# A change to a kernel

A Trainium2 kernel in raw Bass. Each change is traced through the code before it is run; then its result is given, and at the end why.

## The inputs

From the reference program:

~~~python
D_MODEL = 1024
BATCH = 1
SEQ = 256
DEPTH = 1
EPS = 1e-5
ROPE_THETA = 10000.0
GLA_HEADS = 4
GLA_DK = 64
GLA_DV = 128
GLA_GATE_RANK = 16
GLA_GATE_TEMP = 16.0
GLA_CHUNK = 64
GLA_QK = GLA_HEADS * GLA_DK
GLA_V = GLA_HEADS * GLA_DV
DIL_PAIRS = ((128, 1), (512, 4), (2048, 16))
DIL_GROUPS = 3
DIL_HEADS = 4
DIL_HEAD_DIM = 128
DIL_BLOCK = 128
DIL_W = DIL_GROUPS * DIL_HEADS * DIL_HEAD_DIM
DIL_OUT = DIL_HEADS * DIL_HEAD_DIM
N_BRANCHES = 2
MEM_LEN = 256
XATTN_HEADS = 4
XATTN_HEAD_DIM = 128
N_EXPERTS = 32
TOP_K = 4
D_FF = D_MODEL
SWIGLU_ALPHA = 1.702
SWIGLU_LIMIT = 7.0
MOE_BLOCK = 256
IN_SIZES = (GLA_QK, GLA_QK, GLA_V, GLA_V, GLA_GATE_RANK, DIL_W, DIL_W, DIL_W)
D_IN = 2 * GLA_QK + 2 * GLA_V + GLA_GATE_RANK + 3 * DIL_W
kernel_name = "hybrid_gla_dilated_moe_block"
~~~

The reference program's inputs, by name, type and shape:

~~~text
x: float32 [1, 256, 1024]
mem: float32 [1, 256, 1024]
positions: int32 [1, 256]
norm1_g: float32 [1, 1024]
w_in: float32 [1, 1024, 6160]
w_gla_a2: float32 [1, 16, 256]
b_gla_a2: float32 [1, 256]
gla_norm_g: float32 [1, 512]
w_branch_gla: float32 [1, 512, 1024]
w_branch_dil: float32 [1, 512, 1024]
w_branch_gate: float32 [1, 1024, 2048]
b_branch_gate: float32 [1, 2048]
w_mix_out: float32 [1, 1024, 1024]
norm2_g: float32 [1, 1024]
mem_norm_g: float32 [1, 1024]
w_xq: float32 [1, 1024, 512]
w_xkv: float32 [1, 1024, 1024]
w_xo: float32 [1, 512, 1024]
norm3_g: float32 [1, 1024]
w_router: float32 [1, 1024, 32]
b_router: float32 [1, 32]
w_gate: float32 [1, 32, 1024, 1024]
b_gate: float32 [1, 32, 1024]
w_up: float32 [1, 32, 1024, 1024]
b_up: float32 [1, 32, 1024]
w_down: float32 [1, 32, 1024, 1024]
b_down: float32 [1, 32, 1024]
final_norm_g: float32 [1024]
~~~

## The kernel

This version passes the check below. Parts that the changes do not touch are left out, as marked.

~~~python
from collections import namedtuple
from contextlib import ExitStack
import numpy as np
import concourse.bass as bass
from concourse import mybir
F32 = mybir.dt.float32
F16 = mybir.dt.float16
I32 = mybir.dt.int32
U32 = mybir.dt.uint32
ALU = mybir.AluOpType
ACT = mybir.ActivationFunctionType
AX = mybir.AxisListType.X
P = 128
T = 256
TT = T // P
D = 1024
C = D // P
# ... lines 18 to 28 left out
SLOTS = 64
EG = 4
# ... lines 31 to 33 left out
ROUNDS = T // SLOTS
# ... lines 35 to 43 left out
UNIT = 2048
NSLOT = 8
WIDE = 2 * UNIT
# ... lines 47 to 54 left out
HALF = UNIT
# ... lines 56 to 62 left out
for _h in range(0, NH, 2):
# ... lines 64 to 66 left out
    FILLS += [f"pt{_h + _i}{g}" for _i in range(2) for g in range(NG)]
# ... lines 68 to 73 left out
FILLS += ["f_T0", "f_T1", "rt", "f_T2", "f_T3", "rl0", "rl1", "pos", "all"]
SUMS = [f"acc{t}{n}" for t in range(TT) for n in range(2)]
FILLS += SUMS
assert len(set(FILLS)) == len(FILLS)
# ... lines 78 to 81 left out
_N = _TURNED.index("f_T0")
BANK = {f: 4 + SUMS.index(f) if f in SUMS else i % BANKS if i < _N else (i - _N + 2) % 4 for i, f in enumerate(_TURNED)}
BANK["q_g1"] = BANKS - 1
TURN = {f: sum(BANK[e] == BANK[f] for e in FILLS[:i]) for i, f in enumerate(FILLS)}
USES = [sum(BANK[f] == b for f in FILLS) for b in range(BANKS)]
ExpertSems = namedtuple("ExpertSems", [
    "sel_ready", "selG_ready", "gathered", "xg_act", "xg_dve", "selT_full", "selT_act", "selT_dve", "h_full", "hs_act",
    "hs_dve", "T_full", "g_ready", "sg_ready", "act_ready", "y_full", "y_ready", "moe_chain", "lin_chain", "gu_used",
    "gu_half", "dn_used", "group_done", "late_ld"])
def _program(nc, A, out):
    ctx = ExitStack()
    with ctx:
        def sb(name, shape, dt=F32):
            return ctx.enter_context(nc.sbuf_tensor(name, shape, dt))
        def sem(name):
            return ctx.enter_context(nc.semaphore(name))
        ring = sb("ring", [P, NSLOT * WIDE])
        h = sb("h", [P, TT, D])
        reg_a = sb("reg_a", [P, C * T])
        reg_m = sb("reg_m", [P, C * T])
        reg_t = sb("reg_t", [P, C * T])
        reg_g = sb("reg_g", [P, 2 * C * T])
# ... lines 104 to 108 left out
        iota_s = sb("iota_s", [P, SLOTS])
        bT = sb("bT", [P, 2, C, E])
        g3 = sb("g3", [P, C])
        route = sb("route", [P, 3, TT, E])
        st = sb("st", [P, 64])
        nook = sb("nook", [P, UNIT // 2])
# ... lines 115 to 117 left out
        def region(r, at, *shape):
            n = int(np.prod(shape))
            v = r[:, at:at + n]
            if len(shape) == 1:
                return v
            names = "abcdef"[:len(shape)]
            return v.rearrange(f"p ({' '.join(names)}) -> p {' '.join(names)}",
                               **{k: s for k, s in zip(names[1:], shape[1:])})
        tri16, tri_s, ones = (region(nook, i * P, P) for i in range(3))
        w_rt = region(nook, 384, C, E)
        b_rt, fold = region(nook, 640, E), region(nook, 672, E)
        vT = region(nook, 704, 44)
        ssq = region(nook, 748, 4, TT, 4)
        slot = [region(ring, s * WIDE, WIDE) for s in range(NSLOT)]
# ... lines 132 to 136 left out
        S = region(ring, at + 11264, 2, 9 * P)
# ... lines 138 to 147 left out
               .rearrange("p (k n) -> p k n", k=2) for i in range(EARLY)]
        def parts(r, at, chunks):
            return r[:, at:at + chunks * T].bitcast(F16).rearrange("p (k c t) -> p k c t", k=2, c=chunks)
        def paired(u):
            return cut[u % EARLY].rearrange("p k (i c n) -> p k i c n", i=2, c=C)
# ... lines 153 to 159 stand in the diff
        memT = parts(reg_t, 0, C)
        hs = region(reg_t, 0, C, P)
        rtp = region(reg_t, 0, T)
        y = region(reg_t, 1024, 512)
        sel = reg_t[:, 1536:1536 + EG * SLOTS].bitcast(F16).rearrange("p (t n) -> p t n", t=TT)
        xn = region(reg_g, 0, TT, D)
        alr = region(reg_g, 2048, T)
        w2 = region(reg_g, 2304, T)
        trig = region(reg_g, 2688, 3, T)
        lnz = region(reg_g, 3456, TT, T)
        gates = region(reg_g, 0, 2 * C, T)
# ... lines 171 to 177 stand in the diff
        g_sb, sg_sb, l_sb = (region(flat_masks, i * 4 * SLOTS, 4, SLOTS) for i in range(3))
        ogT = parts(reg_o, 0, 4)
        odT = parts(reg_o, 1024, 4)
        oxT = parts(reg_t, 0, 4)
        actT = region(reg_l, 2048, C, SLOTS)
        gateT = region(reg_l, 2560, T)
        extra = (reg_g[:, WIDE // 2:], h[:].rearrange("p t d -> p (t d)"))
# ... lines 185 to 209 left out
        pt = [ctx.enter_context(nc.psum_tensor(f"bank{b}", [P, 512], F32)) for b in range(4)]
        sums = [ctx.enter_context(nc.psum_tensor(f"sums{t}", [P, D], F32)) for t in range(TT)]
        pt += [sums[t][:, n * 512:(n + 1) * 512] for t in range(TT) for n in range(2)]
# ... lines 213 to 217 left out
        f_high, f_low = sem("f_high"), sem("f_low")
# ... lines 219 to 236 left out
        fin_gain, gT_full, gT_done = sem("fin_gain"), sem("gT_full"), sem("gT_done")
        acc_full, fin_ss, fin_ready, stored = sem("acc_full"), sem("fin_ss"), sem("fin_ready"), sem("stored")
        fin_last = sem("fin_last")
        def expert_sems(prefix):
            names = ("sel_ready", "selG_ready", "gathered", "xg_act", "xg_dve", "selT_full", "selT_act", "selT_dve",
# ... lines 242 to 244 left out
            return ExpertSems(late_ld=[sem(f"{prefix}late_ld{s}") for s in range(NSLOT)], **z)
        first_round, more_rounds = expert_sems("a_"), expert_sems("b_")
        def take(eng, name):
            eng.wait_ge(full[BANK[name]], TURN[name] + 1)
            return pt[BANK[name]]
# ... lines 250 to 258 left out
        def bc(ap, n):
            return ap.unsqueeze(2).to_broadcast([ap.shape[0], ap.shape[1], n])
# ... lines 261 to 265 left out
        ORDER = [(0, 0), (1, 0), (0, 1), (1, 1), (2, 0), (2, 1)]
        UPE = len(ORDER)
        SPARE, EXTRA, ANNEX = 2, 8, 14
        HOMES = (SPARE, EXTRA, ANNEX)
        PART = UPE * (EG - 1) + 2
        nook_ld = [sem(f"nook_ld{i}") for i in range(2)]
        FIRST_PIECES = {v: 2 for v in range(NSLOT, NSLOT + UPE)}
        LAST_PIECES = {UPE * (EG - 1) + i: n for i, n in enumerate((2, 2, 2, 2, 2, 4))}
        LAST_PIECES.update({UPE * (EG - 2) + i: 2 for i in (4, 5)})
        SINGLY = UPE * (EG - 2)
        per_group = UPE * EG
# ... lines 277 to 280 left out
        piece_ld = {k: once[i] if i < len(once) else (sem(f"piece_ld{k[0]}_{k[1]}"), 0)
                    for i, k in enumerate(counted)}
        def piece_done(v, i):
            done, already = piece_ld[v, i]
            return done, already + 16
        KINDS = ["first"] + ["steady"] * (HELD_AT - 1) + ["held"] + ["later"] * (GROUPS - HELD_AT - 2) + ["last"]
        assert len(KINDS) == GROUPS
        RING = [v for v in range(per_group) if v not in HOMES]
        assert max(HOMES) < per_group - NSLOT
        def is_held(kind, v):
            return kind == "held" and v in HOMES
        def shift_of(kind, v):
            return sum(u < v for u in HOMES) if kind == "held" else len(HOMES) if kind in ("later", "last") else 0
        def slot_of(kind, v):
            return (v - shift_of(kind, v) + FIRST_SLOT) % NSLOT
        def wide(kind, v):
            if v % 2 or kind in ("first", "more") or is_held(kind, v) or is_held(kind, v + 1) \
                    or (kind == "held" and v == PART) \
                    or (kind == "last" and v >= SINGLY):
                return False
            return slot_of(kind, v) + 1 < NSLOT
        def before(kind, v):
            at = (RING.index(v) if kind == "held" else v) - NSLOT
            return RING[at] if kind == "held" and at >= 0 else at
        ARRIVES, PER_GROUP, landed = {}, {}, [0] * NSLOT
        for n, kind in enumerate(KINDS):
            start = list(landed)
            for v in range(per_group):
                s = slot_of(kind, v)
                if is_held(kind, v) or (kind == "last" and v in LAST_PIECES):
# ... lines 311 to 313 left out
                else:
                    landed[s] += 16 * (FIRST_PIECES.get(v, 1) if kind == "first" else 1)
                ARRIVES.setdefault((kind, v), (s, landed[s], n))
            PER_GROUP[kind] = [b - a for a, b in zip(start, landed)]
        def arrival(kind, v, k):
            if kind == "more":
                s = slot_of(kind, v)
                return more_rounds.late_ld[s], k * (16 * per_group // NSLOT) + 16 * (v // NSLOT + 1)
            s, count, n = ARRIVES[kind, v]
            if kind in ("steady", "later"):
                count = k * PER_GROUP[kind][s] + (count - n * PER_GROUP[kind][s])
            return first_round.late_ld[s], count
        block = ctx.enter_context(nc.Block())
        def expert_groups(eng, body, before_rounds=None, before_round=None, after_rounds=None):
            body(0, 0, first_round, "first")
            with eng.Fori(1, HELD_AT) as n:
                body(n, n, first_round, "steady")
            body(HELD_AT, HELD_AT, first_round, "held")
            with eng.Fori(HELD_AT + 1, ROUNDS_AT) as n:
                body(n, n, first_round, "later")
# ... lines 334 to 346 left out
            with eng.Fori(ROUNDS_AT, GROUPS - 1) as n:
                body(n, n, first_round, "later")
            body(GROUPS - 1, GROUPS - 1, first_round, "last")
        @block.sync
        def _(sp):
            xt_src = A["x"][0].rearrange("(t p) d -> p t d", p=P)
            for t in range(TT):
                sp.dma_start(h[:, t, :], xt_src[:, t, :]).then_inc(ld_x[t], 16)
            def columns(v, e, o, n):
                m, q = ORDER[v % UPE]
# ... lines 357 to 359 left out
            def load_pair(kind, v, e):
                s = slot_of(kind, v)
                sp.dma_start(ring[:, s * WIDE:(s + 2) * WIDE], columns(v, e, 0, 2 * WIDE).rearrange("e p n -> p (e n)"))\
                    .then_inc(first_round.late_ld[s], 16)
            def load(kind, v, e, piece=0, count=1):
                s = slot_of(kind, v)
                done = (more_rounds if kind == "more" else first_round).late_ld[s]
                n = WIDE // count
                o = piece * n
                if kind == "last" and v in LAST_PIECES:
                    done, _ = piece_done(v, piece)
                sp.dma_start(slot[s][:, o:o + n], columns(v, e, o, n).rearrange("e p n -> p (e n)")).then_inc(done, 16)
            def held(v, home, o, n, done):
                e = HELD_AT * EG + v // UPE
                sp.dma_start(home, columns(v, e, o, n).rearrange("e p n -> p (e n)")).then_inc(done, 16)
            def unit_left(v, e0, z):
                m, q = ORDER[v % UPE]
                e = v // UPE
                if m < 2:
                    sp.wait_ge((z.gu_half, z.h_full)[m], 2 * e0 + (2 * e + q + 1))
                else:
                    sp.wait_ge((z.dn_used, z.y_full)[q], e0 + (e + 1))
            def dense_left(i):
                u = max(u for u in range(len(HALVES)) if u % EARLY == i % EARLY)
                if i < EARLY:
                    sp.wait_ge(w_low, u + 1)
                else:
                    take(sp, LAST_FILL[HALVES[u]])
            first = [0]
            def first_unit():
                v = first[0]
                i = slot_of("first", v) - 1
                if v == 0:
                    take(sp, "pv1")
# ... lines 394 to 396 left out
                load("first", v, v // UPE)
                first[0] += 1
            def extra_half(i):
                n = WIDE // 2
                held(EXTRA, extra[i], i * n, n, extra_ld[i])
            for u, name in enumerate(HALVES):
                if u >= EARLY:
                    sp.wait_ge(w_low, u - EARLY + 1)
                o = 0
                if u == 0:
                    o = AHEAD
                    sp.dma_start(raw[0][:, 0:o], A["w_dense"][0, :, 0:o]).then_inc(ld_ahead, 16)
                sp.dma_start(raw[u % EARLY][:, o:], A["w_dense"][u, :, o:]).then_inc(half_ld[u % EARLY], 16)
                if u % 2 == 0 and u // 2 - EARLY in range(ANNEX_PIECES):
                    n = WIDE // ANNEX_PIECES
                    o = (u // 2 - EARLY) * n
                    held(ANNEX, annex[:, o:o + n], o, n, annex_ld)
                if name == "xo0":
                    take(sp, "bd3")
                    held(SPARE, spare[:, 0:WIDE // 2], 0, WIDE // 2, spare_ld)
                if u >= HALVES.index("gla1") and (u - HALVES.index("gla1")) % 2 == 0 and first[0] < NSLOT - EARLY:
                    first_unit()
            per = UPE * EG
            first_unit()
            take(sp, "xs3")
            held(SPARE, spare[:, WIDE // 2:], WIDE // 2, WIDE // 2, spare_ld)
            take(sp, "xt1")
            held(PART, nooks[0], 0, UNIT // 2, nook_ld[0])
            take(sp, "xpv1")
# ... lines 426 to 431 stand in the diff
            for name in SUMS:
                emptied(sp, name)
            extra_half(1)
            def reused(v, chunks, done, count):
                for piece, (used, at) in enumerate(((first_round.gu_used, chunks), (done, count))):
                    sp.wait_ge(used, at)
                    load("first", v, v // UPE, piece, FIRST_PIECES[v])
            reused(8, 1, first_round.gu_half, 1)
            reused(9, 2, first_round.h_full, 1)
            reused(10, 3, first_round.gu_half, 2)
            reused(11, 4, first_round.h_full, 2)
            reused(12, 5, first_round.dn_used, 1)
            reused(13, 6, first_round.y_full, 1)
            for v in range(14, per):
                unit_left(v - NSLOT, 0, first_round)
                load("first", v, v // UPE)
            def body(n, kind):
                def slot_left(v):
                    unit_left(before(kind, v), n * EG, first_round)
                for v in range(per):
                    if is_held(kind, v):
                        continue
                    if wide(kind, v):
                        slot_left(v)
                        slot_left(v + 1)
                        load_pair(kind, v, n * EG + v // UPE)
                    elif not (v % 2 and wide(kind, v - 1)):
# ... lines 459 to 465 stand in the diff
            with sp.Fori(1, HELD_AT) as n:
                body(n, "steady")
            body(HELD_AT, "held")
            with sp.Fori(HELD_AT + 1, ROUNDS_AT) as n:
                body(n, "later")
            sp.wait_ge(over_ready, 1)
            more = sp.value_load(over[0:1, 0:1], min_val=0, max_val=1)
            with sp.If(more > 0):
                with sp.Fori(0, ROUNDS - 1) as r:
                    with sp.Fori(0, GROUPS) as n:
                        sp.wait_ge(more_rounds.group_done, r * GROUPS + n + 1)
                        for v in range(per):
                            if v >= NSLOT:
                                unit_left(v - NSLOT, (r * GROUPS + n) * EG, more_rounds)
                            load("more", v, n * EG + v // UPE)
                sp.wait_ge(more_rounds.group_done, (ROUNDS - 1) * GROUPS + 1)
                sp.nop()
            with sp.Fori(ROUNDS_AT, GROUPS - 1) as n:
                body(n, "later")
            body(GROUPS - 1, "last")
            for t in range(TT):
                sp.wait_ge(fin_last, t + 1)
                sp.dma_start(out[0, t * P:(t + 1) * P, 512:], out_sb[:, t, 512:]).then_inc(stored, 16)
            sp.wait_ge(stored, 16 * 2 * TT)
        @block.gpsimd
        def _(pool):
# ... lines 492 to 514 left out
            pool.iota(iota_s[:], pattern=[[1, SLOTS]], base=1, channel_multiplier=0,
# ... lines 516 to 522 left out
            pool.dma_start(g3[:], A["norm3_g"]).then_inc(ld_route, 16)
# ... lines 524 to 537 left out
            pool.wait_ge(first_round.h_full, 2 * (EG * HELD_AT + SPARE // UPE) + 2)
# ... lines 539 to 544 left out
        def _(act):
            link = chain(act, act_chain)
            act.dma_start(vT[:], A["vecs"]).then_inc(ld_vecs, 16)
            def copy(dst, src):
                return act.activation(dst, src, ACT.Copy)
            def unscaled(dst, src):
                return act.activation(dst, src, ACT.Copy, scale=1 / WS)
# ... lines 552 to 554 left out
            def cut_ahead(name, ahead=2):
                while halves[0] < min(HALVES.index(name) + ahead + 1, len(HALVES)):
# ... lines 557 to 561 left out
                    act.activation(cut[u % EARLY][:, 0, :], raw[u % EARLY], ACT.Copy, scale=WS).then_inc(w_high, 1)
            def high(dst, src, scale):
                act.activation(dst, src, ACT.Copy, scale=scale).then_inc(x_high, 1)
# ... lines 565 to 568 left out
            def squares(norm, src, junk, t, part, n):
                act.activation(junk[:, t, part * n:(part + 1) * n], src[:, t, part * n:(part + 1) * n], ACT.Square,
                               accum_out=ssq[:, norm, t, part:part + 1]).then_inc(norm_ss, 1)
# ... lines 572 to 575 left out
            act.activation(cut[0][:, 0, 0:AHEAD], raw[0][:, 0:AHEAD], ACT.Copy, scale=WS).then_inc(ahead_act, 1)
# ... lines 577 to 583 left out
            act.activation(w_alr16[:, 0], w_alr, ACT.Copy, scale=WS).then_inc(alr_cut, 1)
# ... lines 585 to 594 left out
            act.activation(alr, b[:, 0:T], ACT.Identity, scale=1 / WS, bias=ident[:, 0:1]).then_inc(free_bank("alr"), 1)
# ... lines 596 to 601 left out
            for a in range(2):
                cut_ahead(f"r_g{a}")
                b = take(act, f"r_g{a}")
                act.activation(sr[:, :, a * 256:(a + 1) * 256], two_tiles(b), ACT.Tanh, scale=0.5 / WS)\
# ... lines 606 to 613 left out
            link(act.activation(lnz, lnz, ACT.Exp, scale=-1.0))
# ... lines 615 to 622 left out
            for fc in range(2):
                for t in range(TT):
                    if not (fc and t):
                        cut_ahead(f"k_d{fc}{t}")
                    for i in range(NSUB):
# ... lines 628 to 630 left out
                        act.activation(kS[:, fc, t, i, 0:(i + 1) * SUB], B[:, fc, t * P:t * P + (i + 1) * SUB],
                                       ACT.Exp, scale=-1.0, bias=B[:, fc, a0 + SUB // 2:a0 + SUB // 2 + 1])
                act.activation(kX[:, fc, :], B[:, fc, 0:P], ACT.Exp, scale=-1.0, bias=B[:, fc, P - 1:P])
# ... lines 634 to 653 left out
            def softmax_exp(hd):
                act.wait_ge(s_ready, hd + 1)
                for t, (c0, c1) in enumerate(((0, 3 * P), (3 * P, 9 * P))):
                    act.activation(S[:, hd % 2, c0:c1], S[:, hd % 2, c0:c1], ACT.Exp, scale=ATT_SCALE,
                                   bias=st[:, 36 + 2 * (hd % 2) + t:37 + 2 * (hd % 2) + t],
                                   accum_out=st[:, 40 + 2 * (hd % 2) + t:41 + 2 * (hd % 2) + t]).then_inc(s_exp, 1)
            def probs_T(hd):
                for g in range(NG):
                    b = take(act, f"pt{hd}{g}")
                    copy(PT[:, hd % 2, g, 0, :], b[:, 0:3 * P]).then_inc(p_high, 1)
            def branch_gates(q):
                cut_ahead(f"eg{q}")
                b = take(act, f"eg{q}")
                for i in range(2):
                    c = 2 * q + i
                    ins = act.activation(gates[:, c, :], b[:, i * T:(i + 1) * T], ACT.Tanh, scale=0.5 / WS,
# ... lines 670 to 728 left out
            def x_exp(hd):
                act.wait_ge(xs_max, hd + 1)
                b = pt[BANK[f"xs{hd}"]]
                for t in range(TT):
                    act.activation(xP[:, hd, t, :], b[:, t * M:(t + 1) * M], ACT.Exp, scale=ATT_SCALE,
# ... lines 734 to 755 left out
            def routed_T(q):
                b = take(act, f"f_T{q}")
                for i in range(2):
                    c = 2 * q + i
                    ins = act.activation(fT[:, c, :], b[:, i * T:(i + 1) * T], ACT.Copy, scale=g3[:, c:c + 1])
# ... lines 761 to 773 left out
            for part in range(2):
                cc = slice(4 * part, 4 * part + 4)
                for t in range(TT):
                    act.activation(f16[:, 0, t, cc], h[:, t, :].rearrange("p (c n) -> p c n", c=C)[:, cc], ACT.Copy,
                                   scale=st[:, 6 + t:7 + t]).then_inc(f_high, 1)
# ... lines 779 to 784 left out
            b = take(act, "all")
            act.activation(totals, b[:, 0:E], ACT.Relu, scale=0.5 / SLOTS, bias=neg_half[:, 0:1],
                           accum_out=st[:, 60:61]).then_inc(free_bank("all"), 1)
            residual(1, 0)
# ... lines 789 to 801 stand in the diff
                        copy(gateT[0:E, :], pt[3][0:E, 0:T]).then_inc(gT_done, 1)
                    act.wait_ge(z.h_full, k * 2 * EG + (2 * j + 1))
                    copy(hs[:, 0:4].rearrange("p c q -> p (c q)"), pt[0][:]).then_inc(z.hs_act, 1)
                    if j == 0:
                        act.wait_ge(z.selT_full, 2 * k + 1)
                        copy(selT[:, 0:2].rearrange("p e t s -> p (e t s)"), pt[2][:]).then_inc(z.selT_act, 1)
                    for i in range(2):
# ... lines 809 to 814 stand in the diff
            for t in range(TT):
                act.wait_ge(acc_full, 2 * t + 2)
                if t:
                    act.wait_ge(fin_gain, 1)
                act.activation(xn[:, t, :], sums[t][:], ACT.Square, accum_out=st[:, 56 + t:57 + t]).then_inc(fin_ss, 1)
            for t in range(TT):
# ... lines 821 to 823 left out
                act.activation(o, o, ACT.Copy, scale=st[:, 56 + t:57 + t]).then_inc(fin_ready, 1)
# ... lines 825 to 828 left out
        def _(dve):
# ... lines 830 to 838 left out
            def cut_ahead(name, ahead=2):
                while halves[0] < min(HALVES.index(name) + ahead + 1, len(HALVES)):
# ... lines 841 to 845 left out
            def low(dst, src, scale, hi):
                highs[0] += 1
                dve.wait_ge(x_high, highs[0])
                return dve.scalar_tensor_tensor(dst, src, scale, hi, ALU.mult, ALU.subtract)
# ... lines 850 to 870 left out
            def x_squares(t):
                dve.wait_ge(ld_x[t], 16)
                link(dve.tensor_tensor_reduce(out=xn[:, t, D // 2:], in0=h[:, t, D // 2:], in1=h[:, t, D // 2:], scale=1.0,
# ... lines 874 to 939 left out
            def rotary(name, dst, before):
                if before:
                    emptied(dve, before)
# ... lines 943 to 952 left out
            before = None
            for g in range(NG):
                for a in range(2):
                    rotary(f"q_d{g}{a}", qr[:, 2 * g + a], before)
                    before = f"q_d{g}{a}"
# ... lines 958 to 976 left out
            def rotary_keys(g, before):
                for a in range(2):
                    rotary(f"k_d{g}{a}", kr[:, 2 * g + a], before)
                    before = f"k_d{g}{a}"
                return before
            before = rotary_keys(0, before)
            before = rotary_keys(1, before)
# ... lines 984 to 1029 left out
            def scores(hd):
# ... lines 1031 to 1043 left out
                dve.tensor_tensor_reduce(out=S[:, i, 7 * P:9 * P], in0=b[:, 0:2 * P], in1=maskf[:, 4 * P:6 * P],
                                         scale=1.0, scalar=-3e38, op0=ALU.add, op1=ALU.max,
# ... lines 1046 to 1057 left out
            def probs_T(hd):
                for g in range(NG):
                    b = take(dve, f"pt{hd}{g}")
                    dve.wait_ge(p_high, NG * hd + g + 1)
                    dve.tensor_tensor(PT[:, hd % 2, g, 1, :], b[:, 0:3 * P], PT[:, hd % 2, g, 0, :], ALU.subtract)\
                        .then_inc(free_bank(f"pt{hd}{g}"), 1)
# ... lines 1064 to 1150 left out
            def routed_T(q):
                b = take(dve, f"f_T{q}")
                dve.tensor_tensor(fT[:, 2 * q:2 * q + 2, :], b[:].rearrange("p (a b) -> p a b", a=2),
                                  bc(g3[:, 2 * q:2 * q + 2], T), ALU.mult).then_inc(free_bank(f"f_T{q}"), 1)
# ... lines 1155 to 1162 left out
            def f_low_part(part, t):
                cc = slice(4 * part, 4 * part + 4)
                dve.wait_ge(f_high, TT * part + t + 1)
                hh = h[:, t, :].rearrange("p (c n) -> p c n", c=C)
                dve.scalar_tensor_tensor(f16[:, 1, t, cc], hh[:, cc], st[:, 6 + t:7 + t], f16[:, 0, t, cc],
                                         ALU.mult, ALU.subtract).then_inc(f_low, 1)
# ... lines 1169 to 1200 left out
            def gates_and_lows():
# ... lines 1202 to 1207 left out
                dve.tensor_tensor(gate, gate, bc(st[:, 54:56], E), ALU.mult).then_inc(gate_ready, 1)
            def body(n, k, z, kind):
                first, last = kind == "first", kind == "last"
# ... lines 1211 to 1215 left out
                for t in range(TT):
                    ins = dve.tensor_tensor(sel[:, t, :].rearrange("p (e s) -> p e s", e=EG),
                                            bc(place[:, t, bass.ds(n * EG, EG)], SLOTS), mid(iota_s[:], EG),
                                            ALU.is_equal)
                ins.then_inc(z.sel_ready, 1)
                if first:
# ... lines 1222 to 1232 stand in the diff
                    dve.wait_ge(z.group_done, n)
                for q in range(2):
                    for t in range(TT):
                        s4 = sel[:, t, :].rearrange("p (e s) -> p e s", e=EG)[:, 2 * q:2 * q + 2]
                        ins = dve.tensor_tensor(
                            selG[q][:, t], s4.unsqueeze(2).to_broadcast([P, EG // 2, 2, SLOTS]),
# ... lines 1239 to 1245 stand in the diff
                        dve.wait_ge(z.h_full, k * 2 * EG + (2 * j + 2))
                        dve.tensor_copy(hs[:, 4:8].rearrange("p c q -> p (c q)"), pt[1][:]).then_inc(z.hs_dve, 1)
                    for i in range(2):
                        if i:
                            hidden()
                        if i and j == 0:
                            dve.wait_ge(z.selT_full, 2 * k + 2)
                            dve.tensor_copy(selT[:, 2:4].rearrange("p e t s -> p (e t s)"), pt[3][:])\
                                .then_inc(z.selT_dve, 1)
                        cc = slice(4 * i, 4 * i + 4)
                        up = pt[i][:].rearrange("p (c b s) -> p b c s", c=4, b=2)
                        bias = [bT[:, b, cc, bass.ds(e, 1)].to_broadcast([P, 4, SLOTS]) for b in range(2)]
# ... lines 1258 to 1262 left out
                        link2(dve.tensor_scalar(l_sb, l_sb, LIMIT, -LIMIT, ALU.min, ALU.max))
                        dve.scalar_tensor_tensor(l_sb, l_sb, 1.0, g_sb,
                                                 ALU.add, ALU.mult).then_inc(z.lin_chain, 1)
                        dve.wait_ge(z.lin_chain, k * 2 * EG + (2 * j + i + 1))
# ... lines 1267 to 1272 stand in the diff
                dve.tensor_scalar(place, place, -float(SLOTS), None, ALU.add).then_inc(round_chain, 1)
                dve.wait_ge(round_chain, r + 2)
                dve.memset(st[:, 62:63], 0.0)
            def after_rounds():
                dve.tensor_scalar(place, place, float(SLOTS * (ROUNDS - 1)), None, ALU.add).then_inc(round_chain, 1)
# ... lines 1278 to 1280 left out
            def gained(t, i):
                dve.tensor_tensor(out_sb[:, t, i * 512:(i + 1) * 512], pt[4 + 2 * t + i][:],
# ... lines 1283 to 1294 left out
            for t in range(TT):
                dve.wait_ge(root_done, roots[0] - 1 + t)
                dve.scalar_tensor_tensor(out_sb[:, t, 512:], pt[5 + 2 * t][:], st[:, 56 + t:57 + t], gfin[:, 512:],
                                         ALU.mult, ALU.mult).then_inc(fin_last, 1)
        @block.tensor
        def _(pe):
            mm = pe.matmul
            def fill(name):
                if TURN[name]:
                    pe.wait_ge(free[BANK[name]], TURN[name])
                return pt[BANK[name]]
            def filled(ins, name):
                ins.then_inc(full[BANK[name]], 1)
            def weights(name):
                u = HALVES.index(name)
# ... lines 1310 to 1313 left out
            def feature_major(name, w, rhs, nk, col=0, chunk_ready=None):
                b = fill(name)
                for i in range(2):
                    o = col + i * P
                    for c in range(nk):
                        if chunk_ready and i == 0:
                            chunk_ready(c)
                        for k, (pw, px) in enumerate(PASSES):
                            ins = mm(b[:, i * T:(i + 1) * T], w[:, pw, c, o:o + P], rhs[:, px, c, :],
# ... lines 1323 to 1332 left out
            def token_major(name, w, lhs, nk, tiles, n, chunk_ready=None):
                b = fill(name)
                for i, t in enumerate(tiles):
                    for c in range(nk):
                        if chunk_ready and i == 0:
                            chunk_ready(c)
                        for k, (pw, px) in enumerate(PASSES):
                            ins = mm(b[:, i * n:(i + 1) * n], lhs[:, px, c, t * P:(t + 1) * P], w[:, pw, c, 0:n],
# ... lines 1341 to 1352 left out
            for _ in range(WARM):
                pe.transpose(pt[BANKS - 1][:, 0:P], ident[:], ident[:])
# ... lines 1355 to 1362 left out
            def highs_first(outs, w, cols, before):
                for k, (pw, px) in enumerate(PASSES):
                    for c in range(C):
                        before(k, c)
                        for b, o in zip(outs, cols):
                            ins = mm(b, w[:, pw, c, o:o + P], aT[:, px, c, :], start=(k == 0 and c == 0),
# ... lines 1369 to 1372 left out
            def cut_of(name):
                return cut[HALVES.index(name) % EARLY].rearrange("p k (c n) -> p k c n", n=width(name))
# ... lines 1375 to 1396 left out
            for i in range(2):
                for k, (pw, px) in enumerate(PASSES):
                    for j in range(4):
                        ins = mm(b[32 * j:32 * j + 32, 0:T], w_alr16[:, pw, 4 * i + j, :], aT[:, px, 4 * i + j, :],
# ... lines 1401 to 1407 left out
            for t in range(TT):
                ins = mm(b[:, t * T:(t + 1) * T], alr[:, t * P:(t + 1) * P], w2, start=True, stop=True)
            filled(ins, "lg")
            def rotary_halves(name):
                pe.wait_ge(w_low, HALVES.index(name) + 1)
                w = paired(HALVES.index(name))
                b = fill(name)
                for i in range(2):
                    for c in range(C):
                        for k, (pw, px) in enumerate(PASSES):
                            ins = mm(b[:, i * T:(i + 1) * T], w[:, pw, i, c, :], aT[:, px, c, :],
# ... lines 1419 to 1425 left out
            for fc in range(2):
                for t in range(TT):
                    ins = mm(b[:, fc * T + t * P:fc * T + (t + 1) * P], la[:, t, fc * P:(fc + 1) * P], tri16[:],
# ... lines 1429 to 1462 left out
            def dil_scores(a):
                def both(name, tiles):
                    heads = [(fill(f"s{2 * a + i}{name}"), slice(64 * i, 64 * i + 64)) for i in range(2)]
                    o = 0
                    for g, t in tiles:
                        n = (t + 1) * P
                        for j in range(2):
                            last = [mm(b[:, o:o + n], qr[hp, 2 * g + a, j, t * P:(t + 1) * P], kr[hp, 2 * g + a, j, 0:n],
# ... lines 1471 to 1484 left out
            def dil_out(a):
                b = fill(f"pv{a}")
                for i in range(2):
                    hd = 2 * a + i
                    for g in range(NG):
                        emptied(pe, f"pt{hd}{g}")
                        for pv, pp in PASSES:
                            mm(b[:, i * T:(i + 1) * T], vd[:, pv, 0, g * 512 + hd * P:g * 512 + (hd + 1) * P],
                               PT[:, i, g, pp, 0:T], start=(g == 0 and pv + pp == 0), stop=False)
                    for g in range(NG):
                        for k, (pv, pp) in enumerate(PASSES):
                            ins = mm(b[:, i * T + P:(i + 1) * T], vd[:, pv, 1, g * 512 + hd * P:g * 512 + (hd + 1) * P],
# ... lines 1497 to 1547 left out
            def x_scores(hd):
                emptied(pe, f"xq{hd // 2}")
                b = fill(f"xs{hd}")
                for t in range(TT):
                    ins = mm(b[:, t * M:(t + 1) * M], xq[:, hd, t * P:(t + 1) * P], xk[:, hd, :], start=True,
# ... lines 1553 to 1562 left out
            def x_out(a):
                b = fill(f"xpv{a}")
                for i in range(2):
                    hd = 2 * a + i
                    emptied(pe, f"xt{hd}")
                    for s in range(2):
                        ins = mm(b[:, i * T:(i + 1) * T], xv[:, s, hd * P:(hd + 1) * P], xPT[:, hd, s, :],
# ... lines 1570 to 1603 left out
            for c in range(4):
                if c % 2 == 0:
                    emptied(pe, f"f_T{c // 2}")
                ins = mm(rt[32 * c:32 * c + 32, 0:T], w_rt[:, c, :], fT[:, c, :], start=True, stop=True)
# ... lines 1608 to 1612 left out
            for t in range(TT):
                mm(rl[t][:, 0:E], rtp[:, t * P:(t + 1) * P], fold[:], start=True, stop=False)
            for c in range(4, C):
                if c % 2 == 0:
                    emptied(pe, f"f_T{c // 2}")
                for t in range(TT):
                    ins = mm(rl[t][:, 0:E], fT[:, c, t * P:(t + 1) * P], w_rt[:, c, :], start=False, stop=(c == C - 1))
                    if c == C - 1:
                        filled(ins, f"rl{t}")
            acc = [[pt[4 + 2 * t + n] for n in range(2)] for t in range(TT)]
            pe.wait_ge(f_high, 1)
            wide = f16[:, 0, 0, 0:4, :].rearrange("p c n -> p (c n)")
            def awake(n):
                emptied(pe, "rl1")
                for _ in range(n):
                    mm(rl[1][:], f16[:, 0, 0, 0, :], wide, start=True, stop=True)
            for name in SUMS:
                filled(mm(fill(name)[:], f16[:, 0, 0, 0, :], wide, start=True, stop=False), name)
# ... lines 1631 to 1633 left out
            mm(b[:, 0:TT * E], tri_s[:], mask.rearrange("p a b -> p (a b)"), start=True, stop=False)
            filled(mm(b[:, E:2 * E], ones[:], mask[:, 0, :], start=False, stop=True), "pos")
            b = fill("all")
            mm(b[:, 0:E], ones[:], mask[:, 0, :], start=True, stop=False)
            filled(mm(b[:, 0:E], ones[:], mask[:, 1, :], start=False, stop=True), "all")
            awake(3)
            def gates_T():
                pe.wait_ge(gate_ready, 2)
                for t in range(TT):
                    ins = pe.transpose(pt[3][0:E, t * P:(t + 1) * P], gate[:, t, :], ident[:])
# ... lines 1644 to 1646 left out
            pe.wait_ge(f_low, TT)
            def down_biases():
                pe.wait_ge(ld_late, 16 * 2)
                for t in range(TT):
                    for n in range(2):
                        mm(acc[t][n][:], gateT[0:E, t * P:(t + 1) * P], b_dn[0:E, n * 512:(n + 1) * 512],
                           start=False, stop=False)
# ... lines 1654 to 1670 stand in the diff
                        for nh in range(2):
                            rows_h = slice(64 * nh, 64 * nh + 64)
                            ins = mm(acc[t][nh][:], selT[rows_h, j, t, :], y[rows_h, :], start=False,
                                     stop=last and j == EG - 1)
                            if last and j == EG - 1:
                                ins.then_inc(acc_full, 1)
                    return ins
                def scatter_matrices(q):
                    pe.wait_ge(z.selG_ready, 2 * k + (q + 1))
                    for i in range(2):
                        for t in range(TT):
                            o = (i * TT + t) * P
                            ins = pe.transpose(pt[2 + q][:, o:o + P],
                                               selG[q][:, t, i].rearrange("p a s -> p (a s)"), ident[:])
                    ins.then_inc(z.selT_full, 1)
                def between(j, i):
                    if j == 0:
                        scatter_matrices(i)
# ... lines 1689 to 1698 stand in the diff
                            pe.wait_ge(extra_ld[c // 2], 16)
                        return extra[c // 2].rearrange("p (c n) -> p c n", c=2)[:, c % 2]
                    if is_held(kind, v):
                        home, done, count = {ANNEX: (annex, annex_ld, 16 * ANNEX_PIECES), SPARE: (spare, spare_ld, 32)}[v]
# ... lines 1703 to 1705 left out
                    pieces = (LAST_PIECES if last else {}).get(v, 1)
                    i = c * pieces // 4
                    if c == i * 4 // pieces:
                        pe.wait_ge(*(piece_done(v, i) if pieces > 1 else arrival(kind, v, k)))
# ... lines 1710 to 1727 stand in the diff
                    for c in range(4):
                        ins = pe.transpose(pt[i][:, c * P:(c + 1) * P], hs[:, 4 * i + c, :], ident[:])
                    ins.then_inc(z.T_full, 1)
                def down(j, i, v):
                    pe.wait_ge(z.act_ready, k * 2 * EG + (2 * j + i + 1))
                    for c in range(4):
                        w = loaded(v, c)
                        for nh in range(2):
                            ins = mm(pt[2][64 * nh:64 * nh + 64, :], actT[:, 4 * i + c, :],
                                     w[:, nh * 512:(nh + 1) * 512], start=(i == 0 and c == 0), stop=(i == 1 and c == 3))
# ... lines 1738 to 1745 stand in the diff
                        gates_T()
                        for name in SUMS:
                            emptied(pe, name)
                    if kind == "held" and j == EG - 1:
                        pe.wait_ge(gT_done, 1)
                        down_biases()
                    if last and j == EG - 1:
                        scatter(j - 1)
                    for i in range(2):
                        gate_up(j, i, v + 2 * i)
                        between(j, i)
                        hidden_T(j, i)
                    if j == 0:
# ... lines 1759 to 1764 stand in the diff
                    ins.then_inc(z.group_done, 1)
            def before_rounds():
                mm(pt[0][0:64, 0:64], ident[:, 0:64], ident[:, 0:64], start=True, stop=True)\
                    .then_inc(more_rounds.group_done, 1)
# ... lines 1769 to 1771 left out
def _dense_units(inputs):
# ... lines 1773 to 1779 left out
    for name in HALVES:
# ... lines 1781 to 1785 left out
        elif name[1:3] == "_d":
            u = columns(w_in, dil_at + ("qkv".index(name[0]) * NG + int(name[3])) * 512 + 256 * a, 256)
# ... lines 1788 to 1835 left out
~~~

## The check

Each version is built for the chip and then run in the instruction-level simulator with its race detector on. The run must end, and the outputs must be finite and agree with the reference within bounds. A version can fail by a data race, a semaphore race, a deadlock, NaN or inf, wrong values, a read of memory that it has not written, or a refusal by the build. The simulator fills memory that was never written with NaN and refuses most reads of bytes that still belong to an earlier tile. The race detector takes semaphore waits and drains, with what follows from them, as order. Queue order serves between TensorE's matmuls and transposes, except in the row-tile case below; on another engine it does not order a compute instruction's write after an earlier compute instruction's read, whatever the distance. It also counts as data races, when nothing orders them, two engines on one PSUM bank and 32-partition quadrant, reads included; two matmuls from different row tiles of one tiling mode into one bank and quadrant; and two Pool instructions in which different Q7 cores both read or both write the same 16 partitions, the cores being counted from each operand's start partition. A wait on an engine's compute instruction covers its earlier compute instructions. Most reads of SBUF or PSUM bytes last written under another tensor's name are refused, padding included.

## Change 1, to the kernel above

~~~diff
--- before.py
+++ after.py
@@ -153,7 +153,7 @@
         aT = parts(reg_a, 0, C)
         fT = region(reg_a, 0, C, T)
         f16 = reg_m[:].bitcast(F16).rearrange("p (k t c n) -> p k t c n", k=2, t=TT, c=C)
-        xg = region(reg_a, 0, C, T)
+        xg = region(reg_a, 0, C, 2 * SLOTS)
         memx = region(reg_m, 0, TT, D)
         mergedT = parts(reg_m, 0, C)
         out_sb = region(reg_m, 0, TT, D)
@@ -171,7 +171,7 @@
         xP = region(reg_g, 0, NH, TT, M)
         xPT = region(reg_g, 2048, NH, 2, T)
         selG = (region(reg_l, 2048, TT, EG // 2, 2, SLOTS), region(reg_t, 1024, TT, EG // 2, 2, SLOTS))
-        nooks = (reg_g[:, 0:UNIT // 2], nook[:])
+        nooks = (reg_g[:, 0:UNIT // 2], nook[:], reg_a[:, UNIT // 2:])
         junk = [[region(r, 1024 + t * 512, 512) for t in range(TT)] for r in (reg_t, reg_g)]
         selT = region(reg_g, 1024, EG, TT, P)
         flat_masks = masks[:].rearrange("p m s -> p (m s)")
@@ -426,6 +426,8 @@
             extra_half(0)
             first_unit()
             first_unit()
+            take(sp, "rl1")
+            held(PART, nooks[2], 2 * (UNIT // 2), UNIT // 2, nook_ld[0])
             take(sp, "all")
             held(PART, nooks[1], UNIT // 2, UNIT // 2, nook_ld[1])
             sp.wait_ge(f_low, 2 * TT)
@@ -459,7 +461,7 @@
                         slot_left(v)
                         count = LAST_PIECES.get(v, 1) if kind == "last" else 1
                         if kind == "held" and v == PART:
-                            load(kind, v, n * EG + v // UPE, 1, 2)
+                            load(kind, v, n * EG + v // UPE, 3, 4)
                             continue
                         for piece in range(count):
                             load(kind, v, n * EG + v // UPE, piece, count)
@@ -789,13 +791,15 @@
             residual(1, 1)
             def body(n, k, z, kind):
                 first, last = kind == "first", kind == "last"
-                for q in (0, 2):
-                    act.wait_ge(z.gathered, 4 * k + (q + 1))
+                def chunks_in(s, q):
+                    act.wait_ge(z.gathered, 8 * k + (4 * s + 2 * q + 1))
                     for i in range(2):
-                        c = 2 * q + i
-                        ins = act.activation(xg[:, c, :], pt[2][:, i * T:(i + 1) * T], ACT.Copy,
+                        c = 4 * q + i
+                        ins = act.activation(xg[:, c, :], pt[3 if s else 2 + q][:, i * P:(i + 1) * P], ACT.Copy,
                                              scale=g3[:, c:c + 1])
                     ins.then_inc(z.xg_act, 1)
+                chunks_in(0, 0)
+                chunks_in(0, 1)
                 for j in range(EG):
                     if first and j == 1:
                         act.wait_ge(gT_full, 1)
@@ -809,6 +813,9 @@
                         act.wait_ge(z.g_ready, k * 2 * EG + (2 * j + i + 1))
                         act.activation(sg_sb, g_sb, ACT.Sigmoid,
                                        scale=ALPHA).then_inc(z.sg_ready, 1)
+                    if j == 1:
+                        chunks_in(1, 0)
+                        chunks_in(1, 1)
                     act.wait_ge(z.y_full, k * EG + (j + 1))
                     copy(y, pt[2][:]).then_inc(z.y_ready, 1)
             expert_groups(act, body)
@@ -1222,11 +1229,13 @@
                     gates_and_lows()
                     dve.wait_ge(gate_ready, 2)
                 dve.wait_ge(z.sel_ready, k + 1)
-                def chunks_in(q):
-                    dve.wait_ge(z.gathered, 4 * k + (q + 1))
-                    dve.tensor_tensor(xg[:, 2 * q:2 * q + 2, :], pt[3][:].rearrange("p (a b) -> p a b", a=2),
-                                      bc(g3[:, 2 * q:2 * q + 2], T), ALU.mult).then_inc(z.xg_dve, 1)
-                chunks_in(1)
+                def chunks_in(s, q):
+                    c = 4 * q + 2
+                    dve.wait_ge(z.gathered, 8 * k + (4 * s + 2 * q + 2))
+                    dve.tensor_tensor(xg[:, c:c + 2, :],
+                                      pt[3 if s else 2 + q][:, 2 * P:].rearrange("p (a b) -> p a b", a=2),
+                                      bc(g3[:, c:c + 2], 2 * SLOTS), ALU.mult).then_inc(z.xg_dve, 1)
+                chunks_in(0, 0)
                 if kind == "more":
                     dve.wait_ge(z.group_done, k + 1)
                 elif not first:
@@ -1239,7 +1248,7 @@
                             gate[:, t, bass.ds(n * EG + 2 * q, EG // 2)].unsqueeze(2).unsqueeze(3)
                             .to_broadcast([P, EG // 2, 2, SLOTS]), ALU.mult)
                     ins.then_inc(z.selG_ready, 1)
-                chunks_in(3)
+                chunks_in(0, 1)
                 for j in range(EG):
                     e = n * EG + j
                     def hidden():
@@ -1267,6 +1276,9 @@
                         dve.wait_ge(z.sg_ready, k * 2 * EG + (2 * j + i + 1))
                         dve.tensor_tensor(actT[:, cc, :], l_sb, sg_sb, ALU.mult)\
                             .then_inc(z.act_ready, 1)
+                    if j == 1:
+                        chunks_in(1, 0)
+                        chunks_in(1, 1)
                 assert count[0] == LINKS, count[0]
             def before_round(r):
                 dve.wait_ge(round_chain, r + 1)
@@ -1654,17 +1666,22 @@
             def body(n, k, z, kind):
                 first, last = kind == "first", kind == "last"
                 pe.wait_ge(z.sel_ready, k + 1)
-                def gather(q):
-                    if q >= 2:
-                        pe.wait_ge((z.xg_act, z.xg_dve)[q - 2], 2 * k + 1)
-                        if first:
-                            pe.wait_ge(f_low, 2 * TT)
-                    for i in range(2):
+                def gather(s, q):
+                    if s and q:
+                        pe.wait_ge(z.xg_act, 4 * k + 3)
+                        pe.wait_ge(z.xg_dve, 4 * k + 3)
+                    if s and not q and first:
+                        pe.wait_ge(gT_done, 1)
+                    if first and q and not s:
+                        pe.wait_ge(f_low, 2 * TT)
+                    for i in range(4):
                         for t in range(TT):
                             for part in range(2):
-                                ins = mm(pt[2 + q % 2][:, i * T:(i + 1) * T], f16[:, part, t, 2 * q + i, :],
-                                         sel[:, t, :], start=(t == 0 and part == 0), stop=(t == TT - 1 and part == 1))
-                    ins.then_inc(z.gathered, 1)
+                                ins = mm(pt[3 if s else 2 + q][:, i * P:(i + 1) * P], f16[:, part, t, 4 * q + i, :],
+                                         sel[:, t, s * P:(s + 1) * P], start=(t == 0 and part == 0),
+                                         stop=(t == TT - 1 and part == 1))
+                        if i % 2:
+                            ins.then_inc(z.gathered, 1)
                 def scatter(j, tiles=range(TT)):
                     pe.wait_ge(z.y_ready, k * EG + (j + 1))
                     for t in tiles:
@@ -1689,10 +1706,10 @@
                     elif not (last and j == EG - 1):
                         scatter(j - 1, (i,))
                 def loaded(v, c):
-                    if kind == "held" and v == PART and c < 2:
-                        pe.wait_ge(nook_ld[c], 16)
+                    if kind == "held" and v == PART and c < 3:
+                        pe.wait_ge(*((nook_ld[0], 32), (nook_ld[1], 16))[c % 2])
                         return nooks[c]
-                    if kind == "held" and v == PART and c == 2:
+                    if kind == "held" and v == PART:
                         pe.wait_ge(*arrival(kind, v, k))
                     if is_held(kind, v) and v == EXTRA:
                         if c % 2 == 0:
@@ -1710,18 +1727,18 @@
                     return slot[slot_of(kind, v)].rearrange("p (c n) -> p c n", c=4)[:, c]
                 def gate_up(j, nh, v):
                     for c in range(C):
-                        if j == 0 and nh == 0 and c % 2 == 0:
-                            pe.wait_ge((z.xg_act, z.xg_dve)[c // 2 % 2], 2 * k + (c // 4 + 1))
+                        if j % 2 == 0 and nh == 0 and c % 2 == 0:
+                            pe.wait_ge((z.xg_act, z.xg_dve)[c // 2 % 2], 4 * k + (j + c // 4 + 1))
                         w = loaded(v + c // 4, c % 4)
                         for i, col in enumerate((0, 64)):
-                            ins = mm(pt[nh][col:col + 64, :], xg[:, c, j * SLOTS:(j + 1) * SLOTS],
+                            ins = mm(pt[nh][col:col + 64, :], xg[:, c, j % 2 * SLOTS:(j % 2 + 1) * SLOTS],
                                      w[:, i * 512:(i + 1) * 512], start=(c == 0), stop=(c == C - 1))
                         if c == 3:
                             ins.then_inc(z.gu_half, 1)
                         if first and j == 0 and c in (1, 5):
                             ins.then_inc(z.gu_used, 1)
-                        if j == 0 and nh == 0 and c in (1, 3):
-                            gather(2 + c // 2)
+                        if j == 0 and nh == 0 and c == 1:
+                            gather(0, 1)
                     ins.then_inc(z.h_full, 1)
                 def hidden_T(j, i):
                     pe.wait_ge((z.hs_act, z.hs_dve)[i], k * EG + (j + 1))
@@ -1738,8 +1755,7 @@
                         if first and j == 0 and c == 1:
                             ins.then_inc(z.gu_used, 1)
                     ins.then_inc((z.dn_used, z.y_full)[i], 1)
-                gather(0)
-                gather(1)
+                gather(0, 0)
                 for j in range(EG):
                     v = UPE * j
                     if first and j == 1:
@@ -1759,6 +1775,8 @@
                         pe.wait_ge(z.selT_act, k + 1)
                         pe.wait_ge(z.selT_dve, k + 1)
                     for i in range(2):
+                        if j == 1:
+                            gather(1, i)
                         down(j, i, v + 4 + i)
                 ins = scatter(EG - 1)
                 if not last:
~~~

### Trace

1. The diff in order.
 - `xg` shrinks from `[C, T]` to `[C, 128]` in `reg_a`, words 0 to 1023.
 - `nooks` gains `reg_a[:, 1024:]`.
 - SP gets `take(sp, "rl1")` and a third `held(PART, ...)` on `nook_ld[0]`.
 - The held PART ring load becomes piece 3 of 4.
 - ACT `chunks_in(s, q)`: banks 2 and 3, semaphores `gathered` (now 8 per group) and `xg_act` (now 4).
 - ACT calls it twice more at j == 1.
 - DVE `chunks_in(s, q)`: columns 256 to 511 of the same banks, and `xg_dve`.
 - The second DVE call becomes `(0, 1)`, and two calls are added at j == 1.
 - PE `gather(s, q)`: four chunks of 128 columns, with the increment at odd `i`.
 - `loaded`: c < 3 comes from the nooks.
 - `gate_up`: new counts, `j % 2` columns, and one `gather(0, 1)` at c == 1.
 - `gather(0, 0)` replaces two gathers, and `gather(1, i)` comes before `down` at j == 1.

2. Shapes. `xg` takes 8 * 128 = 1024 words. `nooks[2]` is words 1024 to 2047, so 1024 words, which matches n = `UNIT // 2` = 1024. The two are disjoint. PE reads `xg[:, c, j % 2 * 64 ...]`. Experts 0 and 1 use `sel` columns 0 to 127 (s = 0), and experts 2 and 3 use columns 128 to 255 (s = 1). These fit.

3. Does the new DMA overwrite a live `fT`? `fT` covers all of `reg_a`. The PE reads it for the rt and rl products, and the last of these, c = 7 and t = 1, carries `filled(ins, f"rl{t}")`. `take(sp, "rl1")` waits on that matmul. The Trainium skill's TensorE page states that matmuls complete in program order, so the earlier reads are covered. The ACT and DVE writes of `fT` were awaited by `emptied(pe, f"f_T...")`. The printed lines show no later reader of words 1024 and up.

4. Does sharing `nook_ld[0]` let a wait pass early? Two DMAs give 32. The only printed wait on it is `(nook_ld[0], 32)`, for c = 0 and c = 2, and 32 needs both in full. `nook_ld[1]` gets one DMA and a wait of 16. For c = 3, `arrival` is waited for and slot words 3072 to 4095 are read, which is what piece 3 of 4 (o = 3 * 1024) fills. One +16 is still counted in `landed`. Closed.

5. Gather counts. Each `gather` increments at i = 1 and i = 3. For k = 0 this gives (0,0) -> 1, 2; (0,1) -> 3, 4; (1,0) -> 5, 6; (1,1) -> 7, 8. ACT waits 4s + 2q + 1: 1, 3, 5, 7. DVE waits 4s + 2q + 2: 2, 4, 6, 8. For k = 1 the base is 8, and at the last group it is 8k. ACT scales chunks 4q and 4q+1 from columns 0 to 255; DVE scales 4q+2 and 4q+3 from columns 256 to 511. The values are the right ones. Each accumulation group finishes before the next `start` in that bank, so clearing the bits loses no sum.

6. Which banks do the engines touch at the moment a wait passes? For s = 0, q = 0, the PE writes `pt[2][:, i * P:(i + 1) * P]` for i = 0 to 3, all in bank 2. The increment to 1 rides on the last matmul of i = 1. ACT passes `act.wait_ge(z.gathered, 1)` and reads `pt[2][:, 0:128]`, then `[:, 128:256]`. The PE meanwhile goes on to i = 2 and i = 3, eight more matmuls into `pt[2][:, 256:512]`, on the same 128 partitions. Nothing between i = 1 and i = 2 in `gather` waits on `xg_act`; its waits stand only before the `for i` loop. No order therefore exists between the ACT read and those matmuls. The Trainium skill's PSUM page says that a TensorE write and a ScalarE read in one bank and quadrant collide even at disjoint columns.

7. Could an earlier wait hold ACT back until the bank is complete? ACT's body starts with `chunks_in(0, 0)`, and its only wait is for 1. Value 2 comes from i = 3 and is not demanded. The PE in turn has no wait until `gate_up` asks for `xg_act` 1, after the whole gather. This race is not closed.

8. ACT against DVE in the same bank: DVE waits for 2 and reads `pt[2][:, 256:]`. ACT's reads of `pt[2][:, 0:256]` may still run, because DVE has no wait on `xg_act` and ACT has none on `xg_dve`. That is a second unordered pair on bank 2. The removed code gave ACT bank 2 (q = 0, 2) and DVE bank 3 (q = 1, 3), with one increment after each bank's whole fill, so the engines were apart.

9. The same holds in the other calls. `gather(0, 1)` in bank 3 has ACT at 3 against matmuls for i = 2, 3, and DVE at 4 beside ACT. `gather(1, 0)` and `gather(1, 1)` in bank 3 do it at 5 and 6, and at 7 and 8. A middle group k gives the same pairs at 8k + 1 and so on.

10. Does a deadlock come first? At j = 1 the PE issues `gather(1, 0)`, `down(1, 0)`, then `gather(1, 1)`, which waits `xg_act` and `xg_dve` >= 4k + 3. ACT and DVE reach `chunks_in(1, 0)` after both halves of j = 1. Those halves need `h_full` and `T_full`, both issued before `gather(1, 0)`. `down(1, 0)` needs `act_ready`, which DVE gives before its `chunks_in`. No cycle appears.

11. Is `xg` overwritten while it is read? `chunks_in(1, ...)` needs counts from gathers that the PE issues after both `gate_up` calls of j = 1, so the reads of experts 0 and 1 are complete. `gate_up` at j = 2 waits 4k + 3 and 4k + 4, the third and fourth increments. At j = 0 the waits are 4k + 1 and 4k + 2. Bank 3 before `gather(1, 0)` is freed by the `selT_dve` wait at j = 0, and in the first group by `gT_done`. These close.

12. Weighing. Layout, counts, held pieces and progress hold. The bank sharing in `gather` and `chunks_in` does not: from the first group on, the ACT read of bank 2 is unordered with the PE's writes for i = 2, 3 and with the DVE read. The check counts both as data races whatever the timing. The forecast is a data race on PSUM bank 2, with values that would otherwise be right.

Verdict before the run: it fails with a data race (chance of passing: 4 in 100).

### Result

The version failed with a data race.

~~~text
PsumBankConflict: PSUM bank conflict (core 0): Activation READ(bank2) and the earlier PE WRITE(bank2) both use PSUM bank 2, partitions 0-31, and nothing orders them: the earlier instruction is PE instruction #2669 and engine Activation is only synchronized with PE instructions through #2661.
Prior Instruction I-6698 :  PE Matmult out=[dt.float32@bank2_set+384:[[512, 128], [1, 128]]] in=[dt.float16@reg_t_set+3328:[[4096, 128], [1, 128]], dt.float16@reg_m_set+3456:[[4096, 128], [1, 128]]] start_tensor_calc=False stop_tensor_calc=True tile_size=(128, 128) tile_position=(0, 0)  update:S[a_gathered]++1
Current Instruction I-1252 : ACT Activation wait:S[a_gathered]>=1 out=[dt.float32@reg_a_set:[[2048, 128], [1, 128]]] in=[dt.float32@bank2_set:[[512, 128], [1, 128]], 0, dt.float32@g3_set:[[8, 128], [1, 1]], 0] func=ActivationFunctionType.Copy 
~~~

## Trying a fix

Steps 6 to 9 found it: I-1252 reads bank 2 after `gathered` >= 1, ordered only through #2661, while #2669 (I-6698) writes at +384 for i = 3. ACT must wait for the whole fill, and DVE for ACT's read, in all four calls.

~~~diff
--- before.py
+++ after.py
@@ -793,5 +793,5 @@
                 first, last = kind == "first", kind == "last"
                 def chunks_in(s, q):
-                    act.wait_ge(z.gathered, 8 * k + (4 * s + 2 * q + 1))
+                    act.wait_ge(z.gathered, 8 * k + (4 * s + 2 * q + 2))
                     for i in range(2):
                         c = 4 * q + i
@@ -1233,4 +1233,5 @@
                     c = 4 * q + 2
                     dve.wait_ge(z.gathered, 8 * k + (4 * s + 2 * q + 2))
+                    dve.wait_ge(z.xg_act, 4 * k + (2 * s + q + 1))
                     dve.tensor_tensor(xg[:, c:c + 2, :],
                                       pt[3 if s else 2 + q][:, 2 * P:].rearrange("p (a b) -> p a b", a=2),
~~~

ACT starts after the even `gathered` count, so the fill is complete; DVE starts after the matching `xg_act` count. The PE waits for both engines before it writes either bank again: in `gate_up`, or in `gather(1, 1)`. ACT never waits for `xg_dve`, and its earlier inputs from DVE precede each call, so no cycle forms. The remaining risk is a second fault that this one hid, such as a left-out use of `reg_a` words 1024 and up. Chance of passing: 84 in 100.

The patched version passed the check.

The pass confirms that whole-bank counts and the ACT-to-DVE order close the conflict; the patched version was not run on a chip. The patch cures the fault and gives up only ACT's start at half a fill and its reads beside DVE's, which were the fault. The increments after i = 1 stay, and no printed wait asks for an odd `gathered` value any more. The DVE wait on `gathered` now follows from its `xg_act` wait. No run tested either hunk alone.

## Why change 1 failed

The check's rule decides the case, and the Trainium skill's PSUM page has it too: two engines on one bank and quadrant must be ordered, even at disjoint columns. Before the change, one increment after each bank's whole fill and one reading engine per bank gave that order.

A chip is exposed as well: that page measured such overlaps as `PSUM_COLLISION`, status 1004, with wrong data in the colliding reads. Whether these instructions overlap in time on a chip is not run.

The trace in hindsight. The forecast was right, by the cause reported. Steps 6 and 7 decided it, and both hold. The ACT and DVE reads of one bank in step 8 and the later calls in step 9 follow from the code, but the message names only the PE and ACT pair. The patched version orders all of them. It leaves `loaded`, the `nook_ld[0]` count of 32 and the load into `nooks[2]` as they were, and it passes, which supports steps 3 and 4. Step 10's finding of no deadlock was not reached by the failing run; the patched version keeps the order of the calls, adds a wait of DVE on ACT, and ends. Step 3 relied on printed lines only for later readers of `reg_a`, and some lines there are left out; the pass shows no conflict there.

To carry over. When a change packs more chunks into one PSUM bank or splits its completion signal, check, for accesses that share a 32-partition quadrant, that each engine's read of the bank is ordered with every matmul into it and with every other engine's read of it, whatever the columns.
